# A change to a kernel

A Trainium2 kernel in raw Bass for eight cores. Each change is traced through the code before it is run; then its result is given, and at the end why.

## The inputs

From the reference program:

~~~python
D_MODEL = 1024
BATCH = 8
SEQ = 2048
DEPTH = 1
DEC_BATCH = 128
DEC_SEQ = 1
N_META = 16
CHUNK = 64
HA = 4
DKA = 128
DVA = 128
CONV_A = 4
C_A = 2 * HA * DKA + HA * DVA
HB = 4
DKB = 128
DVB = 256
GATE_RANK = 16
GLA_GATE_NORM = 16.0
D_FF = 2816
CONV_F = 3
EPS = 1e-6
PROJ_SIZES = [HA * DKA, HA * DKA, HA * DVA, HA * DVA, HA, HA,
              HB * DKB, HB * DKB, HB * DVB, HB * DVB, GATE_RANK, D_MODEL, D_MODEL]
D_IN = int(sum(PROJ_SIZES))
def setup_inputs(seed: int = 0) -> dict:
    key = jax.random.key(seed)
    ks = jax.random.split(key, 32)
    nrm = lambda k, s, sc: jax.random.normal(k, s, jnp.float32) * sc
    gain = lambda k, s: 1.0 + 0.01 * jax.random.normal(k, s, jnp.float32)
    dt = jnp.exp(jax.random.uniform(ks[10], (DEPTH, HA), jnp.float32) * (jnp.log(0.1) - jnp.log(1e-3)) + jnp.log(1e-3))
    return {
        'x_prompt': nrm(ks[0], (BATCH, SEQ, D_MODEL), 1.0),
        'x_sample': nrm(ks[1], (DEC_BATCH, DEC_SEQ, D_MODEL), 1.0),
        'state_delta': nrm(ks[2], (DEPTH, DEC_BATCH, HA, DKA, DVA), 0.1),
        'state_delta_conv': nrm(ks[3], (DEPTH, DEC_BATCH, CONV_A - 1, C_A), 1.0),
        'state_gla': nrm(ks[4], (DEPTH, DEC_BATCH, HB, DKB, DVB), 0.1),
        'state_ffn_conv': nrm(ks[5], (DEPTH, DEC_BATCH, CONV_F - 1, D_FF), 1.0),
        'meta_tokens': nrm(ks[6], (N_META, D_MODEL), 1.0),
        'norm_mix': gain(ks[7], (DEPTH, D_MODEL)),
        'w_in': nrm(ks[8], (DEPTH, D_MODEL, D_IN), D_MODEL ** -0.5),
        'w_conv_a': nrm(ks[9], (DEPTH, CONV_A, C_A), CONV_A ** -0.5),
        'a_log': jnp.log(jax.random.uniform(ks[11], (DEPTH, HA), jnp.float32, 1.0, 16.0)),
        'dt_bias': dt + jnp.log(-jnp.expm1(-dt)),
        'w_gk2': nrm(ks[12], (DEPTH, GATE_RANK, HB * DKB), GATE_RANK ** -0.5),
        'b_gk': nrm(ks[13], (DEPTH, HB * DKB), 0.1),
        'onorm_a': gain(ks[14], (DEPTH, DVA)),
        'onorm_b': gain(ks[15], (DEPTH, DVB)),
        'w_a_out': nrm(ks[16], (DEPTH, HA * DVA, D_MODEL), (HA * DVA) ** -0.5),
        'w_b_out': nrm(ks[17], (DEPTH, HB * DVB, D_MODEL), (HB * DVB) ** -0.5),
        'w_o': nrm(ks[18], (DEPTH, D_MODEL, D_MODEL), D_MODEL ** -0.5),
        'norm_ffn': gain(ks[19], (DEPTH, D_MODEL)),
        'w_ffn_in': nrm(ks[20], (DEPTH, D_MODEL, 2 * D_FF), D_MODEL ** -0.5),
        'w_conv_f': nrm(ks[21], (DEPTH, CONV_F, D_FF), CONV_F ** -0.5),
        'b_conv_f': nrm(ks[22], (DEPTH, D_FF), 0.01),
        'w_ffn_out': nrm(ks[23], (DEPTH, D_FF, D_MODEL), D_FF ** -0.5),
        'norm_final': gain(ks[24], (D_MODEL,)),
    }
~~~

## The kernel

This version passes the check below. Parts that the changes do not touch are left out, as marked.

~~~python
import numpy as np
import concourse.bass as bass
import concourse.mybir as mybir
from concourse.bass_utils import run_bass_kernel_spmd
from contextlib import ExitStack
F32 = mybir.dt.float32
BF16 = mybir.dt.bfloat16
AF = mybir.ActivationFunctionType
ALU = mybir.AluOpType
D = 1024
NPC = 2064
NT = 2080
DEC0 = 2064
TILES = [(0, 16)] + [(16 + 128 * i, 128) for i in range(16)] + [(2064, 16)]
SLABS = [(416 * s, 416) for s in range(5)]
QA, KA, VA, ZA, BA, AA, QB, KB, VB, RB, LRB, GA, GB, WEND = 0, 512, 1024, 1536, 2048, 2052, 2056, 2568, 3080, 4104, 5128, 5144, 6168, 7192
DFF = 2816
NF = 22
GRP = 6
# ... lines 20 to 68 left out
def build():
# ... lines 70 to 74 left out
    with st:
        sb = SbAlloc(nc)
        PB = [st.enter_context(nc.psum_tensor("pb%d" % b, [128, 512], F32)) for b in range(8)]
        stage_sems, n_sem = [], [0]
        def sem(name):
            n_sem[0] += 1
            stage_sems.append(nc.alloc_semaphore(name="%s_%d" % (name, n_sem[0])))
            return stage_sems[-1]
# ... lines 83 to 91 left out
        def mm(out, lhsT, rhs, first=True, last=True):
            return pe.matmul(out, lhsT=lhsT, rhs=rhs, start=first, stop=last)
        def tr(out, in_, ident):
            return pe.transpose(out, in_, ident)
        def af(out, in_, func, **kw):
            return act.activation(out=out, in_=in_, func=func, **kw)
        def tt(out, in0, in1, op):
            return dve.tensor_tensor(out=out, in0=in0, in1=in1, op=op)
        def ts(out, in0, s1, op0, s2=None, op1=None):
            if op1 is None:
                return dve.tensor_scalar(out=out, in0=in0, scalar1=s1, scalar2=None, op0=op0)
            return dve.tensor_scalar(out=out, in0=in0, scalar1=s1, scalar2=s2, op0=op0, op1=op1)
        def stt(out, in0, scalar, in1, op0, op1):
            return dve.scalar_tensor_tensor(out=out, in0=in0, scalar=scalar, in1=in1, op0=op0, op1=op1)
# ... lines 106 to 119 left out
        eps_col = sb("eps_col", [128, 4], F32)
# ... lines 121 to 250 left out
        wcount = [0, 0, 0]
        wnext = [0]
        def plan_jobs(parts):
            plan = []
            for n in parts:
                s = wnext[0] % 3
                wnext[0] += 1
                wcount[s] += 16 * n
                plan.append((s, wcount[s]))
            return plan
# ... lines 261 to 271 left out
        wsl = alloc_wsl()
# ... lines 273 to 280 left out
        wplan = plan_jobs([1, 1, 1, 1])
# ... lines 282 to 299 left out
        def pool_qkv():
# ... lines 301 to 305 left out
            for cc in range(12):
# ... lines 307 to 309 left out
                pool.tensor_copy(out=decpre[:, cc, :], in_=p[:, 3 + DEC0:3 + NT]).then_inc(g_pre, 1)
                if cc == 5:
                    pool.wait_ge(p_pre, 20)
                    pool.dma_start(out=wsl[wplan[3][0]][:, :, 0:8], in_=w_in_blk(BA, 8)).then_inc(wld[wplan[3][0]], 16)
        def pe_qkv():
# ... lines 315 to 322 left out
            def proj(cc):
                slot, target = wplan[cc // 4]
                pe.wait_ge(wld[slot], target)
# ... lines 326 to 346 left out
            slot, target = wplan[3]
            pe.wait_ge(wld[slot], target)
# ... lines 349 to 366 left out
        def act_qkv():
            for cc in range(12):
                act.wait_ge(p_prev, cc + 1)
                af(prevT[:, cc, :, :].rearrange("p a b -> p (a b)"), PB[4 + cc % 2][:, 0:48], AF.Copy).then_inc(a_prev, 1)
            def ev_pre(cc):
                for s, (c0, n) in enumerate(SLABS):
# ... lines 373 to 379 left out
                    af(pre[cc % 2][:, 3 + c0:3 + c0 + n], PB[idx % 4][:, 0:n], AF.Copy).then_inc(a_pre, 1)
            def silu(cc):
                act.wait_ge(d_cv, cc + 1)
                if cc >= 8:
                    af(qkv(cc, slice(0, NT)), cv[:, :], AF.Silu)
                    af(decq[:, cc, :], cv[:, DEC0:NT], AF.Silu).then_inc(a_sv, 1)
# ... lines 386 to 391 left out
                af(sq[cc % 2][:, :], sv[cc % 2][:, :], AF.Square).then_inc(a_sq2, 1)
# ... lines 393 to 395 left out
            for cc in range(12):
                if cc + 2 < 12:
                    ev_pre(cc + 2)
                if cc < 8:
                    for s, (c0, n) in enumerate(SLABS):
# ... lines 401 to 404 left out
                        af(rn[r % 2][:, 0:n], PB[4 + r % 2][:, 0:n], AF.Ln, bias=eps_col[:, 0:1]).then_inc(a_lns, 1)
                        act.wait_ge(a_lns, r + 1)
                        if cc < 4:
                            af(rn[r % 2][:, 0:n], rn[r % 2][:, 0:n], AF.Exp, scale=-0.5, bias=eps_col[:, 1:2]).then_inc(a_rn, 1)
                        else:
                            af(rn[r % 2][:, 0:n], rn[r % 2][:, 0:n], AF.Exp, scale=-0.5).then_inc(a_rn, 1)
                if cc + 1 < 12:
                    silu(cc + 1)
        def dve_qkv():
            def conv(cc):
                p = pre[cc % 2]
                dve.wait_ge(a_pre, 5 * cc + 5)
                if cc == 0:
                    dve.wait_ge(a_prev, 12)
                if cc >= 1:
                    dve.wait_ge(a_sv, cc)
                ts(cv[:, 0:NPC], p[:, 0:NPC], wcaT[:, cc, 0:1], ALU.mult)
                ts(cv[:, DEC0:NT], p[:, 3 + DEC0:3 + NT], wcaT[:, cc, 3:4], ALU.mult).then_inc(d_cvs, 1)
                for i in range(1, 4):
                    dve.wait_ge(d_cvs, 3 * cc + i)
                    stt(cv[:, 0:NPC], p[:, i:i + NPC], wcaT[:, cc, i:i + 1], cv[:, 0:NPC], ALU.mult, ALU.add)
                    j = stt(cv[:, DEC0:NT], prevT[:, cc, i - 1, :], wcaT[:, cc, i - 1:i], cv[:, DEC0:NT], ALU.mult, ALU.add)
                    j.then_inc(d_cvs if i < 3 else d_cv, 1)
            conv(0)
            for cc in range(12):
                if cc + 1 < 12:
                    conv(cc + 1)
                if cc < 8:
                    for s, (c0, n) in enumerate(SLABS):
                        r = 5 * cc + s
                        dve.wait_ge(a_rn, r + 1)
                        tt(qkv(cc, slice(c0, c0 + n)), sv[cc % 2][:, c0:c0 + n], rn[r % 2][:, 0:n], ALU.mult).then_inc(d_qk, 1)
                    tt(decq[:, cc, :], sv[cc % 2][:, DEC0:NT], rn[r % 2][:, DEC0 - c0:NT - c0], ALU.mult).then_inc(d_qk, 1)
# ... lines 438 to 476 left out
        g_zero, g_col, p_G, d_tm, a_Ds, d_A0, p_tA, a_B0, d_P0 = (sem(x) for x in "g_zero g_col p_G d_tm a_Ds d_A0 p_tA a_B0 d_P0".split())
        d_tm2, a_D2, p_XZ, a_A, d_B, p_Y, d_P = (sem(x) for x in "d_tm2 a_D2 p_XZ a_A d_B p_Y d_P".split())
        p_kv, a_vb, d_kd, a_kbg, d_qg, p_uw, a_u, d_wT, p_kq, d_atm = (sem(x) for x in "p_kv a_vb d_kd a_kbg d_qg p_uw a_u d_wT p_kq d_atm".split())
        p_wS, d_vn, p_kvo, d_S, a_Sbf, a_ss, a_ol, a_or, d_on, p_ot, a_oT = (sem(x) for x in "p_wS d_vn p_kvo d_S a_Sbf a_ss a_ol a_or d_on p_ot a_oT".split())
        ld_S = [sem("ld_S%d" % i) for i in range(2)]
        st_S = [sem("st_S%d" % i) for i in range(2)]
        p_ks, d_er, a_di, p_bc, a_dt, d_Sn, p_qs, a_od = (sem(x) for x in "p_ks d_er a_di p_bc a_dt d_Sn p_qs a_od".split())
# ... lines 484 to 494 left out
        def act_scalars():
# ... lines 496 to 498 left out
            af(V(32, 36), V(32, 36), AF.Exp).then_inc(s_act, 1)
            act.wait_ge(s_act, 2)
            af(V(32, 36), V(32, 36), AF.Ln, bias=eps_col[:, 2:3]).then_inc(s_act, 1)
            act.wait_ge(s_dve, 3)
            af(V(20, 24), V(12, 16), AF.Exp).then_inc(s_act, 1)
            af(V(24, 28), V(32, 36), AF.Exp).then_inc(s_act, 1)
            act.wait_ge(s_dve, 5)
            af(scd[0:16, 20:24], scd[0:16, 8:12], AF.Exp).then_inc(s_act, 1)
        def dve_scalars():
# ... lines 508 to 523 left out
            tt(V(32, 36), V(16, 20), V(12, 16), ALU.subtract).then_inc(s_dve, 1)
            dve.wait_ge(s_act, 5)
            tt(V(28, 32), V(0, 4), V(20, 24), ALU.mult).then_inc(s_dve, 1)
            dve.tensor_copy(out=scd[0:16, 0:12], in_=sca[0:16, 17, 0:12]).then_inc(s_dve, 1)
            dve.wait_ge(s_act, 6)
            tt(scd[0:16, 32:36], scd[0:16, 20:24], scd[0:16, 4:8], ALU.mult).then_inc(s_dve, 1)
# ... lines 530 to 538 left out
            tt(dvb[:, :, :], decq[:, 8:12, :], dbc[:, 128:192].rearrange("p (h b) -> p h b", h=4), ALU.mult).then_inc(s_dve, 1)
# ... lines 540 to 737 left out
        def act_Ds(ti):
# ... lines 739 to 742 left out
            af(Ds[0:n, :, 0:n], tm[0:n, :, 0:n], AF.Exp, scale=-1.0).then_inc(a_Ds, 1)
        def act_B0(ti):
# ... lines 745 to 748 left out
            af(B[0][0:n, :, 0:n], pbf(3).rearrange("p (h c) -> p h c", h=8)[0:n, 0:4, 0:n], AF.Copy).then_inc(a_B0, 1)
# ... lines 750 to 762 left out
        def act_A(ti, k):
# ... lines 764 to 770 left out
            af(A[(k + 1) % 2][0:n, :, 0:n], heads(2)[0:n, :, 0:n], AF.Copy).then_inc(a_A, 1)
# ... lines 772 to 787 left out
        def act_u(ti):
# ... lines 789 to 792 left out
            af(u[ti % 2][0:n, :, :], heads(4)[0:n, :, :], AF.Copy).then_inc(a_u, 1)
        def act_Sbf(ti, ci):
# ... lines 795 to 797 left out
            af(Sbf[:, :, :], S[:, :, :], AF.Copy).then_inc(a_Sbf, 1)
        def act_norm_o(ti):
# ... lines 800 to 808 left out
            af(t[0:n, 12:13], eps_col[0:n, 0:1], AF.Copy).then_inc(a_ss, 1)
            act.wait_ge(a_ss, ti + 1)
            af(t[0:n, 4:8], t[0:n, 0:4], AF.Ln, scale=1.0 / 128, bias=eps_col[0:n, 0:1]).then_inc(a_ol, 1)
            act.wait_ge(a_ol, ti + 1)
            af(t[0:n, 8:12], t[0:n, 4:8], AF.Exp, scale=-0.5).then_inc(a_or, 1)
        def act_oT(ti):
# ... lines 815 to 818 left out
            af(oaT[:, :, c0:c0 + n], pbf(6).rearrange("p (h c) -> p h c", h=8)[:, 0:4, 0:n], AF.Copy).then_inc(a_oT, 1)
        def act_dec(b, h, step):
            k = 4 * b + h
            if step == 0:
# ... lines 823 to 825 left out
                af(ddiag[:, :], ident_f[:, :], AF.Copy, scale=derr[:, k:k + 1]).then_inc(a_di, 1)
            elif step == 1:
# ... lines 828 to 830 left out
                af(dtmp[:, :], PB[7][:, 0:128], AF.Copy, scale=decq[:, 4 + h, b:b + 1]).then_inc(a_dt, 1)
            else:
                act.wait_ge(p_qs, k + 1)
                af(odec[:, h * 16 + b:h * 16 + b + 1], PB[7][:, 449:450], AF.Copy).then_inc(a_od, 1)
        def act_delta():
# ... lines 836 to 870 left out
            af(fin[:, 64:128], PB[7][:, 0:64], AF.Ln, scale=1.0 / 128, bias=eps_col[:, 0:1]).then_inc(a_df, 1)
            act.wait_ge(a_df, 1)
            af(fin[:, 64:128], fin[:, 64:128], AF.Exp, scale=-0.5).then_inc(a_df, 1)
# ... lines 874 to 895 left out
        def dve_P0(ti):
# ... lines 897 to 900 left out
            tt(P[0][0:n, :, 0:n], pbf(3).rearrange("p (h c) -> p h c", h=8)[0:n, 0:4, 0:n],
               ident_f[0:n, 0:n].unsqueeze(1).broadcast_to([n, 4, n]), ALU.add).then_inc(d_P0, 1)
# ... lines 903 to 907 left out
        def dve_P(ti, k):
# ... lines 909 to 911 left out
            tt(P[(k + 1) % 2][0:n, :, 0:n], heads(4)[0:n, :, 0:n], P[k % 2][0:n, :, 0:n], ALU.add).then_inc(d_P, 1)
# ... lines 913 to 921 left out
        def dve_qg(ti):
# ... lines 923 to 926 left out
            tt(qg[ti % 2][:, :, 0:n], oaT[:, :, c0:c0 + n], eG[:, :, 0:n], ALU.mult).then_inc(d_qg, 1)
        def dve_atm(ti):
            n = TILES[ti][1]
            dve.wait_ge(p_kq, ti + 1)
            tt(atm[ti % 2][0:n, :, 0:n], heads(1)[0:n, :, 0:n], Ds2[0:n, :, 0:n], ALU.mult).then_inc(d_atm, 1)
# ... lines 932 to 937 left out
        def dve_vn(ti, ci):
# ... lines 939 to 945 left out
            tt(vn[rs, :, :], u[ti % 2][rs, :, :], heads(5)[rs, :, :], ALU.subtract).then_inc(d_vn, 1)
        def dve_S(ti, ci):
# ... lines 948 to 951 left out
            for h in range(4):
                stt(S[:, h, :], S[:, h, :], col[ti % 2][:, ci, h:h + 1], heads(5)[:, h, :], ALU.mult, ALU.add).then_inc(d_S, 1)
# ... lines 954 to 961 left out
        def dve_dec(b, h, step):
            k = 4 * b + h
            s = b % 2
            if step == 0:
                dve.wait_ge(p_ks, k + 1)
                stt(derr[:, k:k + 1], PB[7][:, 448:449], dbc[:, 64 + h * 16 + b:65 + h * 16 + b], dvb[:, h, b:b + 1], ALU.mult, ALU.add).then_inc(d_er, 1)
            else:
# ... lines 969 to 971 left out
                stt(Sn[s][:, h, :], Sd[s][:, h, :], dbc[:, h * 16 + b:h * 16 + b + 1], dtmp[:, :], ALU.mult, ALU.add).then_inc(d_Sn, 1)
        def dve_delta():
# ... lines 974 to 1016 left out
            tt(fin[:, 0:64], odec[:, :], odec[:, :], ALU.mult).then_inc(d_df, 1)
            dve.wait_ge(a_df, 2)
            tt(odec[:, :], odec[:, :], fin[:, 64:128], ALU.mult).then_inc(d_df, 1)
            dve.wait_ge(d_df, 4)
            ts(oaT[:, :, DEC0:NT], odec[:, :].rearrange("p (h b) -> p h b", h=4), oncol[:, 0:1], ALU.mult).then_inc(d_df, 1)
# ... lines 1022 to 1031 left out
        wld, wcount, st_out, n_out = [sem("wld%d" % i) for i in range(3)], [0, 0, 0], sem("st_out"), [0]
# ... lines 1033 to 1040 left out
        wsl = alloc_wsl()
        wplan = plan_jobs([1] * 5)
# ... lines 1043 to 1051 left out
        def pool_bproj():
            pool.memset(lrbT[:, :], 1.0).then_inc(b_lr, 1)
            srcs = [w_in_blk(LRB, 16), w_in_blk(QB, 512), w_in_blk(KB, 512), w_in_blk(VB, 512), w_in_blk(VB + 512, 512)]
            for j, src in enumerate(srcs):
# ... lines 1056 to 1058 left out
                pool.dma_start(out=wsl[s][:, :, 0:(16 if j == 0 else 512)], in_=src).then_inc(wld[s], 16)
# ... lines 1060 to 1062 left out
        def pe_bproj():
            for idx in range(NU):
# ... lines 1065 to 1069 left out
                for kc in range(8):
                    if idx < 45:
                        c0, n = SLABS[idx % 5]
                        ncol = 16 if j == 0 else 128
                        w0 = 0 if j == 0 else ((idx - 5) // 5 % 4) * 128
# ... lines 1075 to 1128 left out
        b_sel, b_zero, b_pd, b_ad, b_dd = (sem(x) for x in "b_sel b_zero b_pd b_ad b_dd".split())
        b_z, b_ez, b_lt, b_sf, b_eE, b_eB, b_kh, b_qt, b_at, b_atm = (sem(x) for x in "b_z b_ez b_lt b_sf b_eE b_eB b_kh b_qt b_at b_atm".split())
        b_kvo, b_S, b_Sbb, b_ss, b_ol, b_or, b_on, b_ot, b_oTa, b_oTd = (sem(x) for x in "b_kvo b_S b_Sbb b_ss b_ol b_or b_on b_ot b_oTa b_oTd".split())
        ld_G, st_G = [sem("ld_G%d" % i) for i in range(2)], [sem("st_G%d" % i) for i in range(2)]
        b_vb, b_tm, b_Sn, b_qs, b_od = (sem(x) for x in "b_vb b_tm b_Sn b_qs b_od".split())
# ... lines 1134 to 1192 left out
        def pe_oTb(ti):
# ... lines 1194 to 1196 left out
            for h in range(4):
                for half in range(2):
                    o0 = (h // 2) * 512 + half * 128
                    i = tr(pbf(6 + h % 2)[:, o0:o0 + n], onb[0:n, h, half * 128:(half + 1) * 128], ident_b[0:n, 0:n])
# ... lines 1201 to 1206 left out
        def pe_decq(b, h):
            k = 4 * b + h
            pe.wait_ge(b_Sn, k + 1)
            for half in range(2):
                i = mm(PB[3][:, 256 + half:257 + half], Sgn[b % 2][:, h, half * 128:(half + 1) * 128], decqb[:, h, b:b + 1])
            i.then_inc(b_qs, 1)
        def pe_gla():
            for h in range(4):
                i = mm(PB[0][:, h * 16:(h + 1) * 16], wgk[0:17, h * 128:(h + 1) * 128], lrbT[0:17, DEC0:NT])
# ... lines 1216 to 1243 left out
            for h in range(4):
                for half in range(2):
                    c = (2 * h + half) * 16
                    i = mm(PB[0][:, h * 16:(h + 1) * 16], ones_f[:, :], gtmp[:, c:c + 16], half == 0, half == 1)
            i.then_inc(b_pd, 1)
        def act_lt(ti):
# ... lines 1250 to 1253 left out
            af(ltok[0:n, :], PB[0][0:n, 0:512], AF.Exp, scale=-1.0).then_inc(b_ez, 1)
            act.wait_ge(b_ez, ti + 1)
            af(ltok[0:n, :], ltok[0:n, :], AF.Ln, bias=eps_col[0:n, 2:3]).then_inc(b_lt, 1)
        def act_sums(ti):
# ... lines 1258 to 1264 left out
            af(eE[0:n, :], PB[0][0:n, 0:512], AF.Exp).then_inc(b_eE, 1)
            af(eB[:, :, 0:n], heads(2)[:, :, 0:n], AF.Exp, bias=eps_col[:, 1:2])
            af(eNB[:, :, 0:n], heads(2)[:, :, 0:n], AF.Exp, scale=-1.0)
            af(colb[ti % 2][:, :], heads(2)[:, :, n - 1], AF.Exp).then_inc(b_eB, 1)
        def act_Sbb(ti):
            act.wait_ge(b_S, ti + 1)
            act.wait_ge(b_kvo, ti + 1)
            af(Sbb[:, :, :], Sb[:, :, :], AF.Copy).then_inc(b_Sbb, 1)
        def act_norm_ob(ti):
# ... lines 1274 to 1280 left out
            for h in range(4):
                af(jkb[0:n, h, :], PB[4 + h // 2][0:n, (h % 2) * 256:(h % 2) * 256 + 256], AF.Square, accum_out=t[0:n, h:h + 1])
            af(t[0:n, 12:13], eps_col[0:n, 0:1], AF.Copy).then_inc(b_ss, 1)
            act.wait_ge(b_ss, ti + 1)
            af(t[0:n, 4:8], t[0:n, 0:4], AF.Ln, scale=1.0 / 256, bias=eps_col[0:n, 0:1]).then_inc(b_ol, 1)
            act.wait_ge(b_ol, ti + 1)
            af(t[0:n, 8:12], t[0:n, 4:8], AF.Exp, scale=-0.5).then_inc(b_or, 1)
# ... lines 1288 to 1291 left out
        def act_oTb(ti):
            c0, n = TILES[ti]
            act.wait_ge(b_ot, ti + 1)
            af(ob_half(1, c0, n), ot_bank(1, n), AF.Copy).then_inc(b_oTa, 1)
        def act_decv(b, h):
# ... lines 1297 to 1300 left out
            af(gtmp[:, :], PB[3][:, 0:256], AF.Copy, scale=decqb[:, 4 + h, b:b + 1]).then_inc(b_tm, 1)
        def act_decq(b, h):
            k = 4 * b + h
            act.wait_ge(b_qs, k + 1)
            af(odecb[:, 2 * h:2 * h + 2, b], PB[3][:, 256:258], AF.Copy).then_inc(b_od, 1)
        def act_gla():
            act.wait_ge(b_pd, 1)
            af(gdec[:, :], PB[0][:, 0:64], AF.Exp, scale=-1.0).then_inc(b_ad, 1)
            act.wait_ge(b_ad, 1)
            af(gdec[:, :], gdec[:, :], AF.Ln, bias=eps_col[:, 2:3]).then_inc(b_ad, 1)
            act.wait_ge(b_ad, 2)
            af(gdec[:, :], gdec[:, :], AF.Exp, scale=-1.0 / 16.0).then_inc(b_ad, 1)
# ... lines 1313 to 1338 left out
            af(gtmp[:, 128:192], PB[0][:, 0:64], AF.Ln, scale=1.0 / 256, bias=eps_col[:, 0:1]).then_inc(b_ad, 1)
            act.wait_ge(b_ad, 4)
            af(gtmp[:, 128:192], gtmp[:, 128:192], AF.Exp, scale=-0.5).then_inc(b_ad, 1)
        def dve_S_b(ti):
# ... lines 1343 to 1346 left out
            for h in range(4):
                i = stt(Sb[:, h, :], Sb[:, h, :], colb[ti % 2][:, h:h + 1], PB[6 + h % 2][:, (h // 2) * 256:(h // 2) * 256 + 256], ALU.mult, ALU.add)
            i.then_inc(b_S, 1)
        def dve_khat(ti):
# ... lines 1351 to 1354 left out
            tt(khat[ti % 2][0:n, :], pbf(1)[0:n, 0:512], eE[0:n, :], ALU.mult).then_inc(b_kh, 1)
        def dve_qt(ti):
# ... lines 1357 to 1362 left out
            tt(kt[:, :, 0:n], obT[:, 4:8, c0:c0 + n], eNB[:, :, 0:n], ALU.mult)
            tt(qt[ti % 2][:, :, 0:n], obT[:, 0:4, c0:c0 + n], eB[:, :, 0:n], ALU.mult).then_inc(b_qt, 1)
        def dve_gat(ti):
# ... lines 1366 to 1369 left out
            tt(gat[ti % 2][0:n, :, 0:n], heads(2)[0:n, :, 0:n],
               cn["c_m01"][0:n, 0:n].unsqueeze(1).broadcast_to([n, 4, n]), ALU.mult).then_inc(b_atm, 1)
        def dve_onb(ti):
# ... lines 1373 to 1376 left out
            for h in range(4):
                i = stt(onb[0:n, h, :], PB[4 + h // 2][0:n, (h % 2) * 256:(h % 2) * 256 + 256], gsc[0:n, ti % 2, 8 + h:9 + h], onB_bc[0:n, :], ALU.mult, ALU.mult)
# ... lines 1379 to 1383 left out
        def dve_decS(b, h):
# ... lines 1385 to 1393 left out
            stt(Sgn[s][:, h, :], Sg[s][:, h, :], gdec[:, h * 16 + b:h * 16 + b + 1], gtmp[:, :], ALU.mult, ALU.add).then_inc(b_Sn, 1)
        def dve_gla():
# ... lines 1396 to 1423 left out
            tt(gtmp[:, 0:128], of, of, ALU.mult).then_inc(b_dd, 1)
            dve.wait_ge(b_ad, 5)
            for h in range(4):
                for half in range(2):
                    i = stt(obT[:, 2 * h + half, DEC0:NT], odecb[:, 2 * h + half, :], oncol[:, 1 + half:2 + half],
# ... lines 1429 to 1439 left out
        wld, wcount, st_out, n_out = [sem("wld%d" % i) for i in range(3)], [0, 0, 0], sem("st_out"), [0]
        sb.top = m_gla
        wsl = alloc_wsl()
        wplan = plan_jobs([1] * 3)
        gs = [sb("gs%d" % i, [128, 512], BF16) for i in range(2)]
        c_p, c_a, c_d = sem("c_p"), sem("c_a"), sem("c_d")
        def gate_dst(idx):
            cc, (c0, n) = idx // 5, SLABS[idx % 5]
            return oaT[:, cc, c0:c0 + n] if cc < 4 else obT[:, cc - 4, c0:c0 + n]
        def pool_gate():
            for j, c in enumerate((ZA, RB, RB + 512)):
                pool.dma_start(out=wsl[wplan[j][0]][:, :, :], in_=w_in_blk(c, 512)).then_inc(wld[wplan[j][0]], 16)
        def pe_gate():
            for idx in range(60):
                cc, (c0, n) = idx // 5, SLABS[idx % 5]
                s, target = wplan[cc // 4]
# ... lines 1456 to 1459 left out
                for kc in range(8):
                    i = mm(PB[idx % 4][:, 0:n], wsl[s][:, kc, (cc % 4) * 128:(cc % 4 + 1) * 128], hT[:, kc, c0:c0 + n], kc == 0, kc == 7)
                i.then_inc(c_p, 1)
        def act_gate():
            for idx in range(60):
                n = SLABS[idx % 5][1]
# ... lines 1466 to 1469 left out
        def dve_gate():
            for idx in range(60):
                n = SLABS[idx % 5][1]
                dve.wait_ge(c_a, idx + 1)
                tt(gate_dst(idx), gate_dst(idx), gs[idx % 2][:, 0:n], ALU.mult).then_inc(c_d, 1)
# ... lines 1475 to 1480 left out
        mixT = sb("mixT", [128, 8, NT], BF16)
# ... lines 1482 to 1489 left out
        units = [(oc, c0, n) for oc in range(8) for (c0, n) in SLABS]
        def pool_mix():
# ... lines 1492 to 1495 left out
            for u, (oc, c0, n) in enumerate(units):
                sA, sB, m1 = sgm[u % 2]
                pool.wait_ge(m_d, 2 * u + 2)
                pool.tensor_tensor(out=mixT[:, oc, c0:c0 + n], in0=m1[:, 0:n], in1=sB[:, 0:n], op=ALU.add).then_inc(m_g, 1)
        def pe_mix():
            for u, (oc, c0, n) in enumerate(units):
                b0 = 4 * (u % 2)
                ocs = slice(oc * 128, (oc + 1) * 128)
                for k, (w, src, nk) in enumerate(((wa, oaT, 4), (wga, hT, 8), (wb, obT, 8), (wgb, hT, 8))):
# ... lines 1505 to 1514 left out
        def act_mix():
            for u, (oc, c0, n) in enumerate(units):
# ... lines 1517 to 1524 left out
        def dve_mix():
            for u, (oc, c0, n) in enumerate(units):
# ... lines 1527 to 1531 left out
                tt(m1[:, 0:n], PB[b0][:, 0:n], sA[:, 0:n], ALU.mult).then_inc(m_d, 1)
                dve.wait_ge(m_a, 2 * u + 2)
                tt(sB[:, 0:n], PB[b0 + 2][:, 0:n], sB[:, 0:n], ALU.mult).then_inc(m_d, 1)
# ... lines 1535 to 1540 left out
        x1 = sb("x1", [128, 18, D], F32)
# ... lines 1542 to 1548 left out
        def sp_out():
            for ti in range(18):
                sp.dma_start(out=x1[0:TILES[ti][1], ti, :], in_=tile_src(ti)).then_inc(ld_x, 16)
        def pe_out():
            pe.wait_ge(ld_o, 16)
            for u in range(36):
                ti, half = u // 2, u % 2
# ... lines 1556 to 1558 left out
                for kc in range(8):
                    i = mm(PB[u % 8][0:n, 0:512], mixT[:, kc, c0:c0 + n], wo[:, kc, half * 512:(half + 1) * 512], kc == 0, kc == 7)
                i.then_inc(o_p, 1)
        def dve_out():
            dve.wait_ge(ld_x, 16 * 18)
            for u in range(36):
                ti, half = u // 2, u % 2
                n = TILES[ti][1]
                xs_ = x1[0:n, ti, half * 512:(half + 1) * 512]
                dve.wait_ge(o_p, u + 1)
                tt(xs_, xs_, PB[u % 8][0:n, 0:512], ALU.add).then_inc(o_d, 1)
# ... lines 1570 to 1575 left out
        h2T = sb("h2T", [128, 8, NT], BF16)
        m_h2 = sb.top
        nf_bc = sb("nf_bc", [128, D], F32)
        norm_stage( h2T, nf_bc, I["norm_ffn"][0:1, :].partition_broadcast(128),
                   lambda ti: x1[0:TILES[ti][1], ti, :], None)
        nc.all_engine_barrier()
        sb.top = m_h2
        wcfT = sb("wcfT", [128, NF, 4], F32)
        prevF = sb("prevF", [128, NF, 2, 16], F32)
        lastF = sb("lastF", [128, NF, 2], F32)
        decF = sb("decF", [128, NF, 16], F32)
        m_ffn = sb.top
        wcf_sb = sb("wcf_sb", [4, DFF], F32)
        sfc_sb = sb("sfc_sb", [16, 2, DFF], F32)
        ld_f, f_pw, f_pp, f_ap, f_dw = (sem(x) for x in "ld_f f_pw f_pp f_ap f_dw".split())
        def sp_fprep():
            sp.dma_start(out=wcf_sb[0:3, :], in_=I["w_conv_f"][:, :]).then_inc(ld_f, 16)
            sp.dma_start(out=wcf_sb[3:4, :], in_=I["b_conv_f"][0:1, :]).then_inc(ld_f, 16)
            sp.dma_start(out=sfc_sb[:, :, :], in_=I["sfc"][:, :, :]).then_inc(ld_f, 16)
            sp.wait_ge(ld_f, 48)
            store(sp, O["nfc_s"][:, 0, :], sfc_sb[:, 1, :])
        def pe_fprep():
            pe.wait_ge(ld_f, 48)
            for fc in range(NF):
                i = tr(PB[0][:, fc * 4:fc * 4 + 4], wcf_sb[0:4, fc * 128:(fc + 1) * 128], ident_f[0:4, 0:4])
            i.then_inc(f_pw, 1)
            for fc in range(NF):
                if fc >= 2:
                    pe.wait_ge(f_ap, fc - 1)
                for r in range(2):
                    i = tr(PB[1 + fc % 2][:, r * 16:r * 16 + 16], sfc_sb[0:16, r, fc * 128:(fc + 1) * 128], ident_f[0:16, 0:16])
                i.then_inc(f_pp, 1)
        def act_fprep():
            for fc in range(NF):
                act.wait_ge(f_pp, fc + 1)
                af(prevF[:, fc, :, :].rearrange("p a b -> p (a b)"), PB[1 + fc % 2][:, 0:32], AF.Copy).then_inc(f_ap, 1)
        def dve_fprep():
            dve.wait_ge(f_pw, 1)
            dve.tensor_copy(out=wcfT[:, :, :].rearrange("p a b -> p (a b)"), in_=PB[0][:, 0:NF * 4]).then_inc(f_dw, 1)
        sp_fprep()
        pe_fprep()
        act_fprep()
        dve_fprep()
        sp.wait_ge(st_out, n_out[0])
        nc.all_engine_barrier()
        sb.top = m_ffn
        wsl = alloc_wsl()
        preF = [sb("preF%d" % i, [128, 2 + NT], F32) for i in range(2)]
        cvf = sb("cvf", [128, NT], F32)
        gu = [sb("gu%d" % i, [128, NT], BF16) for i in range(2)]
# ... lines 1626 to 1779 stand in the diff
                dve.wait_ge(ld_nf, 16)
                dve.wait_ge(f_g, NF)
            dve.wait_ge(f_rs, ti)
            if ti >= 3:
                dve.wait_ge(st_y[ti % 2], 16 * ((ti - 1) // 2))
            stt(preF[ti % 2][0:n, 0:D], x1[0:n, ti, :], fst[0:n, ti, 2:3], nfin[0:n, :], ALU.mult, ALU.mult).then_inc(f_y, 1)
        def sp_ffn():
            sp.dma_start(out=nfin[:, :], in_=I["norm_final"][0:1, :].partition_broadcast(128)).then_inc(ld_nf, 16)
            for ti in range(1, 18):
                n = TILES[ti][1]
                sp.wait_ge(f_y, ti)
                dst = O["y_s"][:, :] if ti == 17 else O["y_p"][128 * (ti - 1):128 * ti, :]
                sp.dma_start(out=dst, in_=preF[ti % 2][0:n, 0:D]).then_inc(st_y[ti % 2], 16)
        sp_ffn()
        pool_ffn()
        pe_ffn()
        act_ffn()
        dve_ffn()
        sp.wait_ge(st_y[1], 16 * 9)
        sp.wait_ge(st_y[0], 16 * 8)
        nc.all_engine_barrier()
        sb.top = m_ffn
        fo = sb("fo", [16, DFF], F32)
        fo2 = sb("fo2", [2, DFF], F32)
        t_p, t_a, t_d = sem("t_p"), sem("t_a"), sem("t_d")
        def pe_tail():
            for fc in range(NF):
                bk = 4 + 2 * (fc % 2)
                if fc >= 2:
                    pe.wait_ge(t_d, fc - 1)
                    pe.wait_ge(t_a, fc - 1)
                tr(PB[bk][0:16, 0:128], decF[:, fc, :], ident_f[:, :])
                tr(PB[bk + 1][0:2, 0:128], lastF[:, fc, :], ident_f[:, :]).then_inc(t_p, 1)
        def dve_tail():
            for fc in range(NF):
                dve.wait_ge(t_p, fc + 1)
                dve.tensor_copy(out=fo[0:16, fc * 128:(fc + 1) * 128], in_=PB[4 + 2 * (fc % 2)][0:16, 0:128]).then_inc(t_d, 1)
        def act_tail():
            for fc in range(NF):
                act.wait_ge(t_p, fc + 1)
                af(fo2[0:2, fc * 128:(fc + 1) * 128], PB[5 + 2 * (fc % 2)][0:2, 0:128], AF.Copy).then_inc(t_a, 1)
        def sp_tail():
            sp.wait_ge(t_d, NF)
            store(sp, O["nfc_s"][:, 1, :], fo[0:16, :])
            sp.wait_ge(t_a, NF)
# ... lines 1825 to 1833 left out
def _core_inputs(inp, c):
    f = lambda a: np.ascontiguousarray(a, dtype=np.float32)
    m = {
# ... lines 1837 to 1844 left out
        "norm_final": f(inp["norm_final"]).reshape(1, D),
    }
    return m
def kernel(**inp):
# ... lines 1849 to 1853 left out
    for c in range(8):
        m = _core_inputs(inp, c)
        m.update(cst)
        in_maps.append(m)
# ... lines 1858 to 1871 left out
~~~

## The check

Each version is built for the chip and then run in the instruction-level simulator with its race detector on. The run must end, and the outputs must be finite and agree with the reference within bounds. A version can fail by a data race, a semaphore race, a deadlock, NaN or inf, wrong values, a read of memory that it has not written, or a refusal by the build. The simulator fills memory that was never written with NaN and refuses most reads of bytes that still belong to an earlier tile.

## Change 1, to the kernel above

~~~diff
--- before.py
+++ after.py
@@ -1626,154 +1626,158 @@
         aT = sb("aT", [128, GRP, NT], BF16)
         fst = sb("fst", [128, 18, 4], F32)
         nfin = sb("nfin", [128, D], F32)
-        jobs = []
-        for g0 in range(0, NF, GRP):
-            gn = min(GRP, NF - g0)
-            jobs += [("pair", p, g0) for p in range(g0 // 2, (g0 + gn) // 2)]
-            jobs += [("down", g0, gn, 0), ("down", g0, gn, 1)]
-        wplan = plan_jobs([2 if jb[0] == "pair" else 1 for jb in jobs])
         ld_nf = sem("ld_nf")
         f_mm, f_pre, f_gu, f_aT, f_x1 = (sem(x) for x in "f_mm f_pre f_gu f_aT f_x1".split())
         f_cs, f_cv, f_g, f_set = (sem(x) for x in "f_cs f_cv f_g f_set".split())
         f_sq, f_ln, f_rs, f_y = (sem(x) for x in "f_sq f_ln f_rs f_y".split())
         st_y = [sem("st_y%d" % i) for i in range(2)]
-        groups = []
+        seq = []
+        for fc in range(NF):
+            if fc == 0:
+                seq += [("u", 0), ("u", 1)]
+            seq.append(("g", fc))
+            if fc + 2 < NF:
+                seq.append(("u", fc + 2))
+            if (fc + 1) % GRP == 0 or fc == NF - 1:
+                g0 = fc // GRP * GRP
+                seq += [("d", g0, fc + 1 - g0, 0), ("d", g0, fc + 1 - g0, 1)]
+        jobs, job_of, groups, last_use = [], {}, [], {}
         n_x1 = 0
-        for ji, jb in enumerate(jobs):
-            if jb[0] == "pair":
-                for kind in "ug":
-                    for jj in range(2):
-                        fc = 2 * jb[1] + jj
-                        for s in range(5):
-                            groups.append((ji, kind, fc, s, f_pre if kind == "u" else f_aT, 5 * fc + s + 1))
-            else:
-                for ti in range(18):
+        for it in seq:
+            key = it if it[0] == "d" else ("p", it[1] // 2)
+            if key not in job_of:
+                job_of[key] = len(jobs)
+                jobs.append(key)
+            for s in range(18 if it[0] == "d" else 5):
+                if it[0] == "d":
                     n_x1 += 1
-                    groups.append((ji, "d", jb, ti, f_x1, n_x1))
-        order_of = {(g[1], g[2], g[3]): i for i, g in enumerate(groups)}
-        done_at = {g[0]: i + 1 for i, g in enumerate(groups)}
-        down_job = {jb[1]: ji for ji, jb in enumerate(jobs) if jb[0] == "down" and jb[3] == 1}
+                    groups.append((job_of[key], it, s, f_x1, n_x1))
+                else:
+                    groups.append((job_of[key], it, s, f_pre if it[0] == "u" else f_aT, 5 * it[1] + s + 1))
+            last_use[job_of[key]] = len(groups)
+        at = {(g[1], g[2]): i for i, g in enumerate(groups)}
+        wplan = plan_jobs([2 if jb[0] == "p" else 1 for jb in jobs])
+        NB = 8
         def w_ffn_blk(c0, ncol):
             return I["w_ffn_in"][:, c0:c0 + ncol].rearrange("(k p) n -> p k n", p=128)
         def pool_ffn():
             for i in range(2):
                 j = pool.memset(preF[i][:, 0:2], 0.0)
             j.then_inc(f_set, 1)
-            def load(ji):
-                jb = jobs[ji]
+            for ji, jb in enumerate(jobs):
                 s = wplan[ji][0]
                 if ji >= 3:
-                    pool.wait_ge(f_mm, done_at[ji - 3])
-                if jb[0] == "pair":
+                    pool.wait_ge(f_mm, last_use[ji - 3])
+                if jb[0] == "p":
                     pool.dma_start(out=wsl[s][:, :, 0:256], in_=w_ffn_blk(256 * jb[1], 256)).then_inc(wld[s], 16)
                     pool.dma_start(out=wsl[s][:, :, 256:512], in_=w_ffn_blk(DFF + 256 * jb[1], 256)).then_inc(wld[s], 16)
                 else:
                     _, g0, gn, half = jb
                     src = I["w_ffn_out"][g0 * 128:(g0 + gn) * 128, half * 512:(half + 1) * 512].rearrange("(k p) n -> p k n", p=128)
                     pool.dma_start(out=wsl[s][:, 0:gn, :], in_=src).then_inc(wld[s], 16)
-            load(0)
-            load(1)
-            for ji, jb in enumerate(jobs):
-                if ji + 2 < len(jobs):
-                    load(ji + 2)
-                if jb[0] == "pair":
-                    for jj in range(2):
-                        fc = 2 * jb[1] + jj
-                        pool.wait_ge(f_pre, 5 * fc + 5)
-                        pool.tensor_copy(out=lastF[:, fc, :], in_=preF[fc % 2][:, NPC:2 + NPC])
-                        pool.tensor_copy(out=decF[:, fc, :], in_=preF[fc % 2][:, 2 + DEC0:2 + NT]).then_inc(f_g, 1)
         def pe_ffn():
-            for i, (ji, kind, what, s, rel, val) in enumerate(groups):
+            for i, (ji, it, s, rel, val) in enumerate(groups):
                 slot, target = wplan[ji]
-                new = i == 0 or groups[i - 1][0] != ji
-                if new:
+                if s == 0:
                     pe.wait_ge(wld[slot], target)
-                if i >= 4:
-                    pe.wait_ge(groups[i - 4][4], groups[i - 4][5])
-                if kind == "d":
-                    _, g0, gn, half = what
+                if i >= NB:
+                    pe.wait_ge(groups[i - NB][3], groups[i - NB][4])
+                if it[0] == "d":
+                    _, g0, gn, half = it
                     c0, n = TILES[s]
-                    if new and half == 0:
+                    if s == 0 and half == 0:
                         pe.wait_ge(f_aT, 5 * (g0 + gn))
                     for k in range(gn):
-                        j = mm(PB[i % 4][0:n, 0:512], aT[:, k, c0:c0 + n], wsl[slot][:, k, :], k == 0, k == gn - 1)
+                        j = mm(PB[i % NB][0:n, 0:512], aT[:, k, c0:c0 + n], wsl[slot][:, k, :], k == 0, k == gn - 1)
                 else:
                     c0, n = SLABS[s]
-                    w0 = (what % 2) * 128 + (256 if kind == "g" else 0)
+                    w0 = (it[1] % 2) * 128 + (256 if it[0] == "g" else 0)
                     for k in range(8):
-                        j = mm(PB[i % 4][:, 0:n], wsl[slot][:, k, w0:w0 + 128], h2T[:, k, c0:c0 + n], k == 0, k == 7)
+                        j = mm(PB[i % NB][:, 0:n], wsl[slot][:, k, w0:w0 + 128], h2T[:, k, c0:c0 + n], k == 0, k == 7)
                 j.then_inc(f_mm, 1)
         def act_ffn():
-            for ji, jb in enumerate(jobs):
-                if jb[0] == "pair":
-                    for jj in range(2):
-                        fc = 2 * jb[1] + jj
-                        if fc < 2:
-                            act.wait_ge(f_set, 1)
-                        else:
-                            act.wait_ge(f_cv, fc - 1)
-                            act.wait_ge(f_g, fc - 1)
-                        for s, (c0, n) in enumerate(SLABS):
-                            i = order_of[("u", fc, s)]
-                            act.wait_ge(f_mm, i + 1)
-                            af(preF[fc % 2][:, 2 + c0:2 + c0 + n], PB[i % 4][:, 0:n], AF.Copy).then_inc(f_pre, 1)
-                    for jj in range(2):
-                        fc = 2 * jb[1] + jj
-                        act.wait_ge(f_cv, fc + 1)
-                        if fc >= 2:
-                            act.wait_ge(f_aT, 5 * (fc - 1))
-                        af(gu[fc % 2][:, :], cvf[:, :], AF.Gelu_apprx_tanh).then_inc(f_gu, 1)
-                elif ji == len(jobs) - 1:
-                    for ti in range(1, 18):
-                        n = TILES[ti][1]
-                        act.wait_ge(f_x1, n_x1 - 17 + ti)
-                        if ti > 1:
-                            act.wait_ge(f_sq, ti - 1)
-                        else:
-                            act.wait_ge(f_gu, NF)
-                        af(cvf[0:n, 0:D], x1[0:n, ti, :], AF.Square, accum_out=fst[0:n, ti, 0:1])
-                        af(fst[0:n, ti, 3:4], eps_col[0:n, 0:1], AF.Copy).then_inc(f_sq, 1)
-                        act.wait_ge(f_sq, ti)
-                        af(fst[0:n, ti, 1:2], fst[0:n, ti, 0:1], AF.Ln, scale=1.0 / D, bias=eps_col[0:n, 0:1]).then_inc(f_ln, 1)
-                        act.wait_ge(f_ln, ti)
-                        af(fst[0:n, ti, 2:3], fst[0:n, ti, 1:2], AF.Exp, scale=-0.5).then_inc(f_rs, 1)
+            def evict_u(fc):
+                if fc < 2:
+                    act.wait_ge(f_set, 1)
+                else:
+                    act.wait_ge(f_cv, fc - 1)
+                for s, (c0, n) in enumerate(SLABS):
+                    i = at[(("u", fc), s)]
+                    act.wait_ge(f_mm, i + 1)
+                    if fc >= 2 and s == 4:
+                        act.wait_ge(f_g, fc - 1)
+                    af(preF[fc % 2][:, 2 + c0:2 + c0 + n], PB[i % NB][:, 0:n], AF.Copy).then_inc(f_pre, 1)
+            for it in seq:
+                if it[0] == "u":
+                    evict_u(it[1])
+                    fc = it[1] - 1
+                elif it == ("g", NF - 2):
+                    fc = NF - 1
+                else:
+                    continue
+                if fc < 0:
+                    continue
+                act.wait_ge(f_cv, fc + 1)
+                if fc >= 2:
+                    act.wait_ge(f_aT, 5 * (fc - 1))
+                af(gu[fc % 2][:, :], cvf[:, :], AF.Gelu_apprx_tanh).then_inc(f_gu, 1)
+            for ti in range(1, 18):
+                n = TILES[ti][1]
+                act.wait_ge(f_x1, n_x1 - 17 + ti)
+                if ti > 1:
+                    act.wait_ge(f_sq, ti - 1)
+                else:
+                    act.wait_ge(f_gu, NF)
+                af(cvf[0:n, 0:D], x1[0:n, ti, :], AF.Square, accum_out=fst[0:n, ti, 0:1])
+                af(fst[0:n, ti, 3:4], eps_col[0:n, 0:1], AF.Copy).then_inc(f_sq, 1)
+                act.wait_ge(f_sq, ti)
+                af(fst[0:n, ti, 1:2], fst[0:n, ti, 0:1], AF.Ln, scale=1.0 / D, bias=eps_col[0:n, 0:1]).then_inc(f_ln, 1)
+                act.wait_ge(f_ln, ti)
+                af(fst[0:n, ti, 2:3], fst[0:n, ti, 1:2], AF.Exp, scale=-0.5).then_inc(f_rs, 1)
         def dve_ffn():
-            for ji, jb in enumerate(jobs):
-                if jb[0] == "pair":
-                    _, p, g0 = jb
-                    for jj in range(2):
-                        fc = 2 * p + jj
-                        pr = preF[fc % 2]
-                        dve.wait_ge(f_pre, 5 * fc + 5)
-                        if fc:
-                            dve.wait_ge(f_gu, fc)
-                        ts(cvf[:, 0:NPC], pr[:, 0:NPC], wcfT[:, fc, 0:1], ALU.mult, wcfT[:, fc, 3:4], ALU.add)
-                        ts(cvf[:, DEC0:NT], pr[:, 2 + DEC0:2 + NT], wcfT[:, fc, 2:3], ALU.mult, wcfT[:, fc, 3:4], ALU.add).then_inc(f_cs, 1)
-                        for i in range(1, 3):
-                            dve.wait_ge(f_cs, 2 * fc + i)
-                            stt(cvf[:, 0:NPC], pr[:, i:i + NPC], wcfT[:, fc, i:i + 1], cvf[:, 0:NPC], ALU.mult, ALU.add)
-                            j = stt(cvf[:, DEC0:NT], prevF[:, fc, i - 1, :], wcfT[:, fc, i - 1:i], cvf[:, DEC0:NT], ALU.mult, ALU.add)
-                            j.then_inc(f_cs if i < 2 else f_cv, 1)
-                        dve.wait_ge(f_gu, fc + 1)
-                        if fc == g0 and g0:
-                            dve.wait_ge(f_mm, done_at[down_job[g0 - GRP]])
-                        for s, (c0, n) in enumerate(SLABS):
-                            i = order_of[("g", fc, s)]
-                            dve.wait_ge(f_mm, i + 1)
-                            tt(aT[:, fc - g0, c0:c0 + n], gu[fc % 2][:, c0:c0 + n], PB[i % 4][:, 0:n], ALU.mult).then_inc(f_aT, 1)
-                    continue
-                half = jb[3]
-                last = ji == len(jobs) - 1
+            def conv(fc):
+                pr = preF[fc % 2]
+                dve.wait_ge(f_pre, 5 * fc + 5)
+                if fc:
+                    dve.wait_ge(f_gu, fc)
+                ts(cvf[:, 0:NPC], pr[:, 0:NPC], wcfT[:, fc, 0:1], ALU.mult, wcfT[:, fc, 3:4], ALU.add)
+                ts(cvf[:, DEC0:NT], pr[:, 2 + DEC0:2 + NT], wcfT[:, fc, 2:3], ALU.mult, wcfT[:, fc, 3:4], ALU.add).then_inc(f_cs, 1)
+                for i in range(1, 3):
+                    dve.wait_ge(f_cs, 2 * fc + i)
+                    stt(cvf[:, 0:NPC], pr[:, i:i + NPC], wcfT[:, fc, i:i + 1], cvf[:, 0:NPC], ALU.mult, ALU.add)
+                    j = stt(cvf[:, DEC0:NT], prevF[:, fc, i - 1, :], wcfT[:, fc, i - 1:i], cvf[:, DEC0:NT], ALU.mult, ALU.add)
+                    j.then_inc(f_cs if i < 2 else f_cv, 1)
+            def gate(fc):
+                dve.wait_ge(f_gu, fc + 1)
+                if fc % GRP == 0 and fc:
+                    dve.wait_ge(f_mm, last_use[job_of[("d", fc - GRP, GRP, 1)]])
+                for s, (c0, n) in enumerate(SLABS):
+                    i = at[(("g", fc), s)]
+                    dve.wait_ge(f_mm, i + 1)
+                    tt(aT[:, fc % GRP, c0:c0 + n], gu[fc % 2][:, c0:c0 + n], PB[i % NB][:, 0:n], ALU.mult).then_inc(f_aT, 1)
+            def down(it):
+                _, g0, gn, half = it
+                last = g0 + gn == NF and half == 1
                 for ti in range(18):
                     n = TILES[ti][1]
-                    i = order_of[("d", jb, ti)]
+                    i = at[(it, ti)]
                     xs_ = x1[0:n, ti, half * 512:(half + 1) * 512]
                     dve.wait_ge(f_mm, i + 1)
-                    tt(xs_, xs_, PB[i % 4][0:n, 0:512], ALU.add).then_inc(f_x1, 1)
+                    tt(xs_, xs_, PB[i % NB][0:n, 0:512], ALU.add).then_inc(f_x1, 1)
                     if last and ti >= 2:
                         dve_final(ti - 1)
                 if last:
                     dve_final(17)
+            conv(0)
+            for it in seq:
+                if it[0] == "g":
+                    gate(it[1])
+                    if it[1] + 1 == NF - 1:
+                        conv(NF - 1)
+                elif it[0] == "u" and it[1] >= 2:
+                    conv(it[1] - 1)
+                elif it[0] == "d":
+                    down(it)
         def dve_final(ti):
             n = TILES[ti][1]
             if ti == 1:
~~~

### Trace

1. The diff, hunk by hunk.
- The old `jobs` list and its `plan_jobs` call go. A flat `seq` of ("u", fc), ("g", fc), ("d", g0, gn, half) replaces them; `jobs`, `job_of`, `groups`, `last_use`, `at` and `wplan` are derived from it. Weight slots `wsl[0..2]`, semaphores `wld`.
- `NB = 8`: PSUM ring `PB[0..7]` in place of `PB[i % 4]`.
- `pool_ffn`: a plain loop of loads gated by `last_use[ji - 3]`. The block with the `lastF` and `decF` copies from `preF` and `.then_inc(f_g, 1)` is removed.
- `pe_ffn`: walks the new groups, waits `wld` at `s == 0`, frees banks eight groups back.
- `act_ffn`: `evict_u` writes `preF`, waits `f_g` only at slab 4; the gelu is delayed by one; the final norm loop moves out.
- `dve_ffn`: `conv`, `gate`, `down` called in `seq` order. `dve_final` is unchanged.

2. The sequence. `seq` starts u0, u1, g0, u2, g1, u3, g2, u4, g3, u5, g4, u6, g5, u7, d(0,6,0), d(0,6,1), g6, u8, g7, u9. Groups: u0 = 0..4, u1 = 5..9, g0 = 10..14, u2 = 15..19, g1 = 20..24, u3 = 25..29. The last items are g21 and d(18,4,0), d(18,4,1). There are 220 slab groups and 8 * 18 = 144 down groups. The lookups `at[(("u", fc), s)]` and `job_of[("d", fc - GRP, GRP, 1)]` use keys that exist: for fc = 6 the key is ("d", 0, 6, 1). Table construction closes without a fault.

3. The PSUM ring. Group i reuses bank i % 8 after `pe.wait_ge(groups[i - NB][3], groups[i - NB][4])`. For i = 8 (u1, s = 3) that is group 0, `f_pre` >= 1. For i = 18 (u2, s = 3) it is group 10, g0 s = 0, `f_aT` >= 1. Each release counter is incremented by the reader of that bank: ScalarE for "u", VectorE for "g" and "d". Two groups in flight lie in different banks, so PE writes and reads of other groups stay in separate banks. The earlier stage ended with `nc.all_engine_barrier()`, so banks 4..7 are free. Bank collisions close on that wait together with each reader's `f_mm` wait.

4. What became of `f_g`? It is created in `f_cs, f_cv, f_g, f_set = (sem(x) ...)`. Its only increment was the removed line `pool.tensor_copy(out=decF[:, fc, :], ...).then_inc(f_g, 1)`. The new pool loop holds only `dma_start` calls that increment `wld[s]`, after the memsets that increment `f_set`.
- PE increments `f_mm`.
- ScalarE increments `f_pre`, `f_gu`, `f_sq`, `f_ln`, `f_rs`.
- VectorE increments `f_cs`, `f_cv`, `f_aT`, `f_x1`, and `f_y` in `dve_final`.
- SP increments `ld_nf` and `st_y`.
The hunk covers old lines 1626 to 1779 and the text continues printed from 1780, so nothing of this stage is hidden. No instruction raises `f_g`.

5. Who waits on `f_g`? In `evict_u`: `if fc >= 2 and s == 4: act.wait_ge(f_g, fc - 1)`, first with fc = 2 and value 1. In `dve_final(1)`: `dve.wait_ge(f_g, NF)`, value 22.

6. Running the first trips by hand.
- ScalarE: `evict_u(0)` waits `f_set` 1 and `f_mm` 1..5; `f_pre` becomes 5; then fc = -1, continue. `evict_u(1)` brings `f_pre` to 10.
- VectorE: `conv(0)` waits `f_pre` 5 and raises `f_cv` to 1.
- ScalarE: gelu of 0 raises `f_gu` to 1.
- VectorE: `gate(0)` takes `f_gu` 1 and `f_mm` 11..15; `f_aT` becomes 5. At seq item u2 it runs `conv(1)`: `f_pre` 10 and `f_gu` 1 hold; `f_cv` becomes 2.
- ScalarE: item g0 is a `continue`; item u2 calls `evict_u(2)`. `f_cv` >= 1 holds. Slabs 0..3 bring `f_pre` to 14. At slab 4 it waits `f_mm` 20, met, then `f_g` >= 1. The value is 0.

7. Can anything break that wait? VectorE goes on to `gate(1)`, which needs `f_gu` 2; that gelu is issued by ScalarE only after `evict_u(2)` returns. PE runs g1 (20..24), then u3: i = 25 needs `f_pre` 13, i = 26 needs 14, i = 27 needs group 19's `f_pre` 15, which is the stopped eviction. So `f_mm` stops at 27. Pool passes job 3, whose wait is `last_use[0]` = 25, and stops at job 4 on `last_use[1]`, the end of g3. SP waits `f_y` 1. All five queues stand still, on every schedule.

8. The weight ring on its own. Jobs in first-use order: p0 = 0, p1 = 1, p2 = 2, p3 = 3, d(0,6,0) = 4, d(0,6,1) = 5, p4 = 6. Job 6 takes slot 0 and waits `last_use[3]`. Pair 3 is used by u6, u7, g6, g7, so that value is the end of g7. PE's order is g6, u8, g7, and u8 must wait for job 6's `wld` target (32 + 32 + 32 = 96 on slot 0). So PE waits at u8 for a load that waits for g7, which follows u8 in PE's own order. This is a second, independent cycle. The prefix cases before it are clean: job 3 waits for g1 while u6 comes after g4, and job 4 waits for g3 and job 5 for g5, which both precede the down items.

9. Remaining places. `lastF` and `decF` lose their only writers, yet `pe_tail` transposes `decF[:, fc, :]` and `lastF[:, fc, :]`. They would be read there although nothing has written them, but the tail lies behind a barrier that is never reached. The early slabs of `evict_u(fc)` may overwrite `preF[fc % 2]` after `f_cv` >= fc - 1, when the conv of fc - 2 is done; slab 4 covers columns 1666..2081, which alone hold 2064..2081. That split would suit a Pool copy that no longer exists. Operands of the moved ScalarE and VectorE instructions keep their former memories and shapes, with only bank indices changed.

10. A race before the stop? `cvf` is rewritten by `conv(1)` after `f_gu` 1; `gu[1]` is not yet written; `aT[:, 0, ...]` is written once. `preF[0]` is rewritten by `evict_u(2)` after `f_cv` 1, the last increment of `conv(0)`. That increment is on the second of two `stt` instructions; the first, also reading `preF[0]`, precedes it on VectorE's strict FIFO queue, and the Trainium skill says the next operation starts only after the pipe empties unless it is not held. Here both read SBUF partitions starting at 0, and the pairing stays as it was before the rewrite. No race stands out.

11. Weighing. Two cycles: the missing `f_g` increment stops ScalarE at u2 slab 4, and the weight ring would stop PE at u8. The first is met earlier and is certain on every schedule; the unwritten `lastF` and `decF` would come only after both. The forecast is a deadlock in the FFN stage, first at `act.wait_ge(f_g, 1)`.

Verdict before the run: it deadlocks (chance of passing: 2 in 100).

### Result

The version deadlocked.

~~~text
DeadlockException: Deadlock detected!
simulate(): machine quiescent with 5 timeline(s) still parked — deadlock:
  Core 0: ACT is stuck at I-19243 (EventSemaphore, just before kernel.py:97): f_g_180 (Sem142) is 0 and must be >= 1. Nothing found on this core adds to it under that name.
  Core 0: PE is stuck at I-16486 (EventSemaphore, just before kernel.py:93): f_pre_174 (Sem136) is 14 and must be >= 15. ACT I-19244 (Activation, kernel.py:97) would add 1, but comes 1 instruction after I-19243, where ACT is stuck; 95 more instructions would add to it.
  Core 0: DVE is stuck at I-19701 (EventSemaphore, just before kernel.py:99): f_gu_175 (Sem137) is 1 and must be >= 2. ACT I-19246 (Activation, kernel.py:97) would add 1, but comes 3 instructions after I-19243, where ACT is stuck; 20 more instructions would add to it.
  Core 0: SP is stuck at I-16163 (EventSemaphore, just before kernel.py:1796): f_y_185 (Sem147) is 0 and must be >= 1. DVE I-20396 (TensorScalarPtr, kernel.py:105) would add 1, but comes 695 instructions after I-19701, where DVE is stuck; 16 more instructions would add to it.
  Core 0: PL is stuck at I-16208 (EventSemaphore, just before kernel.py:1677): f_mm_173 (Sem135) is 27 and must be >= 45. PE I-16494 (Matmult, kernel.py:93) would add 1, but comes 8 instructions after I-16486, where PE is stuck; 336 more instructions would add to it.
~~~

## Trying a fix

Steps 4 to 7 find it: `f_g_180` is 0 at ACT's wait because Pool's copies left, holding `f_pre_174` at 14. Step 8's cycle would follow. A repair must restore the copies between loads and give pair 4 the first down slot, free before u8; moving only one leaves a deadlock.

~~~diff
--- before.py
+++ after.py
@@ -1657,5 +1657,11 @@
             last_use[job_of[key]] = len(groups)
         at = {(g[1], g[2]): i for i, g in enumerate(groups)}
-        wplan = plan_jobs([2 if jb[0] == "p" else 1 for jb in jobs])
+        wplan, wfree, slot_end = [], [], [0, 0, 0]
+        for ji, jb in enumerate(jobs):
+            ws = slot_end.index(min(slot_end))
+            wfree.append(slot_end[ws])
+            slot_end[ws] = last_use[ji]
+            wcount[ws] += 32 if jb[0] == "p" else 16
+            wplan.append((ws, wcount[ws]))
         NB = 8
         def w_ffn_blk(c0, ncol):
@@ -1665,8 +1671,17 @@
                 j = pool.memset(preF[i][:, 0:2], 0.0)
             j.then_inc(f_set, 1)
+            copied = [0]
+            def copies(limit):
+                while copied[0] < NF and at[(("u", copied[0]), 4)] < limit:
+                    fc = copied[0]
+                    pool.wait_ge(f_pre, 5 * fc + 5)
+                    pool.tensor_copy(out=lastF[:, fc, :], in_=preF[fc % 2][:, NPC:2 + NPC])
+                    pool.tensor_copy(out=decF[:, fc, :], in_=preF[fc % 2][:, 2 + DEC0:2 + NT]).then_inc(f_g, 1)
+                    copied[0] += 1
             for ji, jb in enumerate(jobs):
                 s = wplan[ji][0]
+                copies(wfree[ji])
                 if ji >= 3:
-                    pool.wait_ge(f_mm, last_use[ji - 3])
+                    pool.wait_ge(f_mm, wfree[ji])
                 if jb[0] == "p":
                     pool.dma_start(out=wsl[s][:, :, 0:256], in_=w_ffn_blk(256 * jb[1], 256)).then_inc(wld[s], 16)
@@ -1676,4 +1691,5 @@
                     src = I["w_ffn_out"][g0 * 128:(g0 + gn) * 128, half * 512:(half + 1) * 512].rearrange("(k p) n -> p k n", p=128)
                     pool.dma_start(out=wsl[s][:, 0:gn, :], in_=src).then_inc(wld[s], 16)
+            copies(len(groups))
         def pe_ffn():
             for i, (ji, it, s, rel, val) in enumerate(groups):
~~~

Each slot goes to the job whose predecessor there ends first: job 6 waits for the end of d(0,6,0), before u8. Copies and loads stand in PE's group order, so neither should block the other. `f_g` reaches 22, and `lastF` and `decF` are written. Risks are a race at the early slabs, whose columns end at 1665 while the copies start at 2064, and `wcount` across left-out lines. Both look small, so a pass is likely. Chance of passing: 88 in 100.

The patched version passed the check.

The run confirms that the patched version ends with right values and no race reported; it was not run on a chip. The patch cures both stops and keeps the eight banks and the new sequence. It gives up the loads-only Pool loop: job 3's load now also waits for `f_pre` 15, through the copy of u2. The copies and the slot choice were not tested apart, so "moving only one leaves a deadlock" rests on the trace. The words "A repair must" say too much: the run shows only that this repair is enough.

## Why change 1 failed

A count that nothing raises never meets its wait; the code and the message give this rule. Before the change, Pool's copies stood among the loads.

The second rule is PE's order: a slot's last use must precede the first use of the job that takes it. Formerly a pair ended before the next job began, so three slots sufficed.

A chip would hang too: the hang page of the Trainium skill names unsatisfiable semaphore waits as a cause.

The trace in hindsight. Steps 4 to 7 decided the first stop, and the run bore them out.

Step 8 reached a real cycle in the code, but "32 + 32 + 32 = 96" drops the 16 that the gate stage's `plan_jobs([1] * 3)` left on slot 0; the printed lines give 112, unless a left-out line makes new `wld` semaphores.

In step 10's "the first, also reading `preF[0]`" the "also" is wrong: the incrementing `stt` reads `prevF`, and only the first reads `preF[0]`.

The failing run settles the first stop alone. The patched version passes with both places mended, so the weight ring and the unwritten `lastF` and `decF` were never met in a run and rest on the code.

To carry over. When a rewrite drops a block of instructions, list every `then_inc` and every buffer write in it, and find who still waits on or reads them. When job order changes, check that each slot's release precedes the job's first use in PE's order.
